# A change to a kernel

A Trainium2 kernel in Tile. Each change is traced through the code before it is run; then its result is given, and at the end why.

## The inputs

From the reference program:

~~~python
D_MODEL = 1024
BATCH = 1
SEQ = 1024
DEPTH = 1
DEC_BATCH = 8
DEC_SEQ = 4
PAST_LEN = 2048
PAGE_SIZE = 128
HEAD_DIM = 64
ATTN_DIM = D_MODEL // 2
N_Q_HEADS = ATTN_DIM // HEAD_DIM
N_KV_HEADS = N_Q_HEADS // 4
KV_DIM = N_KV_HEADS * HEAD_DIM
CONV_DIM = D_MODEL - ATTN_DIM
CONV_GROUPS = CONV_DIM // HEAD_DIM
CONV_WIDTH = 3
WINDOW = 128
ROPE_THETA = 10000.0
IN_PROJ_DIM = ATTN_DIM + 2 * KV_DIM + 3 * CONV_DIM
N_EXPERT_GROUPS = 4
EXPERTS_PER_GROUP = 8
N_EXPERTS = N_EXPERT_GROUPS * EXPERTS_PER_GROUP
TOP_K_IN_GROUP = 2
EXPERT_HIDDEN = D_MODEL // 2
MOE_BLOCK = 128
RMS_EPS = 1e-5
kernel_name = "hybrid_swa_sink_shortconv_hmoe_step"
_drawn_inputs = setup_inputs
def setup_inputs(seed: int = 0) -> dict:
    key = jax.random.key(seed)
    ks = jax.random.split(key, 25)
    f32 = jnp.float32
    keep = min(WINDOW, PAST_LEN)
    d_in = D_MODEL ** -0.5
    def nrm(k, shape, s):
        return jax.random.normal(k, shape, f32) * s
    return {
        "x_prompt": nrm(ks[0], (BATCH, SEQ, D_MODEL), 1.0),
        "x_sample": nrm(ks[1], (DEC_BATCH, DEC_SEQ, D_MODEL), 1.0),
        "cache_k": nrm(ks[2], (DEPTH, DEC_BATCH, keep, N_KV_HEADS, HEAD_DIM), 1.0),
        "cache_v": nrm(ks[3], (DEPTH, DEC_BATCH, keep, N_KV_HEADS, HEAD_DIM), 1.0),
        "state_conv": nrm(ks[4], (DEPTH, DEC_BATCH, CONV_WIDTH - 1, CONV_DIM), 1.0),
        "c_prompt": nrm(ks[5], (BATCH, D_MODEL), 1.0),
        "c_sample": nrm(ks[6], (DEC_BATCH, D_MODEL), 1.0),
        "attn_norm": 1.0 + nrm(ks[7], (DEPTH, D_MODEL), 0.1),
        "ffn_norm": 1.0 + nrm(ks[8], (DEPTH, D_MODEL), 0.1),
        "w_mod": nrm(ks[9], (DEPTH, D_MODEL, 6 * D_MODEL), 0.5 * d_in),
        "b_mod": nrm(ks[10], (DEPTH, 6 * D_MODEL), 0.02),
        "w_in": nrm(ks[11], (DEPTH, D_MODEL, IN_PROJ_DIM), d_in),
        "conv_w": nrm(ks[12], (DEPTH, CONV_WIDTH, CONV_DIM), CONV_WIDTH ** -0.5),
        "attn_sinks": nrm(ks[13], (DEPTH, N_Q_HEADS), 1.0),
        "out_norm_attn": 1.0 + nrm(ks[14], (DEPTH, ATTN_DIM), 0.1),
        "out_norm_conv": 1.0 + nrm(ks[15], (DEPTH, CONV_DIM), 0.1),
        "w_out": nrm(ks[16], (DEPTH, D_MODEL, D_MODEL), d_in),
        "w_group": nrm(ks[17], (DEPTH, D_MODEL, N_EXPERT_GROUPS), d_in),
        "b_group": nrm(ks[18], (DEPTH, N_EXPERT_GROUPS), 0.01),
        "w_expert": nrm(ks[19], (DEPTH, D_MODEL, N_EXPERTS), d_in),
        "b_expert": nrm(ks[20], (DEPTH, N_EXPERTS), 0.01),
        "w_gate": nrm(ks[21], (DEPTH, N_EXPERTS, D_MODEL, EXPERT_HIDDEN), d_in),
        "w_up": nrm(ks[22], (DEPTH, N_EXPERTS, D_MODEL, EXPERT_HIDDEN), d_in),
        "w_down": nrm(ks[23], (DEPTH, N_EXPERTS, EXPERT_HIDDEN, D_MODEL), EXPERT_HIDDEN ** -0.5),
        "final_norm": 1.0 + nrm(ks[24], (D_MODEL,), 0.1),
    }
def setup_inputs(seed=0):
    import zlib
    import numpy as np
    out = dict(_drawn_inputs(seed))
    spreads = {}
    factors = {'attn_sinks': 8.0, 'b_group': 25.54, 'b_expert': 24.888, 'out_norm_attn': 2.772}
    for name, (base, spread) in spreads.items():
        noise = np.random.default_rng([zlib.crc32(name.encode()), seed]).standard_normal(out[name].shape)
        drawn = base * np.exp(spread * noise) if base else spread * noise
        out[name] = __import__('jax').numpy.asarray(drawn.astype(out[name].dtype))
    for name, factor in factors.items():
        out[name] = (out[name] * factor).astype(out[name].dtype)
    return out
~~~

## The kernel

This version passes the check below. Parts that the changes do not touch are left out, as marked.

~~~python
from contextlib import ExitStack
import numpy as np
import concourse.bass as bass
import concourse.tile as tile
from concourse import mybir
from concourse._compat import with_exitstack
F32 = mybir.dt.float32
F32R = mybir.dt.float32r
BF16 = mybir.dt.bfloat16
F16 = mybir.dt.float16
I32 = mybir.dt.int32
AF = mybir.ActivationFunctionType
OP = mybir.AluOpType
AX = mybir.AxisListType
D = 1024
KC = D // 128
NP_ = 1024
NS = 32
NT = NP_ + NS
NB = 9
THIRD = NT // 3
EPS = 1e-5
NE = 32
# ... lines 24 to 31 stand in the diff
W0 = 65
WS, WE, W2, WQ, WN = 1, 8, 1, 1, 2
# ... lines 34 to 40 stand in the diff
    _AT[_n] = (_NC, _w)
    _NC += _w
def shape_constants():
    c = np.zeros((128, _NC), np.float32)
    p = np.arange(128)
    def put(name, v):
        a, w = _AT[name]
        c[:, a:a + w] = np.broadcast_to(np.asarray(v, np.float64).reshape(-1, w), (128, w))
    inv = (10000.0 ** (-(np.arange(32) / 32))).astype(np.float32)
    pos = np.zeros((128, 9), np.float32)
    for b in range(8):
        pos[:, b] = 128 * b + p
    pos[:, 8] = 2048 + p % 4
    ang = (pos[:, :, None] * inv[None, None, :]).astype(np.float32).astype(np.float64)
    put("cos", np.cos(ang).reshape(128, -1))
    put("sin", np.sin(ang).reshape(128, -1))
    j = np.arange(256)[None, :]
    q = p[:, None] + 128
    put("pmask", np.where((j <= q) & (q - j < 128), 0.0, -BIG))
    n, i = (p % 32) // 4, p % 4
    put("sm1", np.where(n[:, None] == np.arange(8)[None], 0.0, -BIG))
    put("sm2", np.where(np.arange(128)[None] >= i[:, None] + 1, 0.0, -BIG))
    m = np.arange(32)[None]
    put("sm3", np.where((m // 4 == n[:, None]) & (m % 4 <= i[:, None]), 0.0, -BIG))
    put("ident", np.eye(128))
    put("tri", p[:, None] < p[None, :])
    put("rev", 31 - np.arange(32))
    put("vtab", p[:, None])
    put("jtab", 128 * np.arange(9))
# ... lines 70 to 76 stand in the diff
@with_exitstack
def tile_kernel(ctx, tc, A, outs, dbg=None, stop=None):
    nc = tc.nc
    PE, ACT, DVE, POOL, SP = nc.tensor, nc.scalar, nc.vector, nc.gpsimd, nc.sync
    ctx.enter_context(tc.manual_schedule())
    y_p, y_s, nk_p, nv_p, ncv_p, nk_s, nv_s, ncv_s = outs
    per = ctx.enter_context(tc.tile_pool(name="per", bufs=1))
    sm = ctx.enter_context(tc.tile_pool(name="sm", bufs=2))
    dram = ctx.enter_context(tc.tile_pool(name="dram", bufs=1, space=bass.MemoryType.DRAM))
    ps = ctx.enter_context(tc.tile_pool(name="ps", bufs=1, space=bass.MemoryType.PSUM))
    def bank(tag, bufs):
        return ps.tile([128, 512], F32, tag=tag, name=tag, bufs=bufs)
    def acc():
        return bank("acc", 4)
# ... lines 91 to 94 left out
    NCL = _AT["iota"][0]
# ... lines 96 to 98 left out
    def C(name):
        a, w = _AT[name]
        return con[:, a:a + w]
    ident = C("ident")
    cos = C("cos").rearrange("p (b d) -> p b d", d=32)
    sin = C("sin").rearrange("p (b d) -> p b d", d=32)
    bo = C("bo").rearrange("p (c m) -> p c m", m=4)
    neghalf = per.tile([128, 8], F32, name="neghalf")
    POOL.memset(neghalf, -0.5)
    modbuf = dram.tile([9, 6 * D], F32, name="modbuf")
    h2buf = dram.tile([NT, D], F32, name="h2buf")
    x1buf = dram.tile([NT, D], F32, name="x1buf")
    ybuf = dram.tile([2 * NT, D], F32, name="ybuf")
    xp = A["x_prompt"][0]
    xs = A["x_sample"].rearrange("n s d -> (n s) d")
    def pb(b):
        return 128 if b < 8 else 32
    def xrows(b):
        return xp[b * 128:(b + 1) * 128, :] if b < 8 else xs
    def toks(b):
        return slice(128 * b, 128 * b + pb(b))
    def third(th):
        return slice(th * THIRD, (th + 1) * THIRD)
    def rstd(ss, n, w, scale, eng=None):
# ... lines 123 to 127 left out
        (eng or POOL).tensor_scalar(tv, ss, scale, EPS, op0=OP.mult, op1=OP.add)
        POOL.tensor_tensor(r[:n, :w], t[:n, :w], neghalf[:n, :w], op=OP.pow)
        return r
    def split(raw, hi, lo, eng=None):
        ACT.activation(hi, raw, AF.Copy)
        (eng or DVE).tensor_tensor(lo, raw, hi.bitcast(F32), op=OP.subtract)
    def passes(o, st_h, st_l, mv_h, mv_l, first, last):
        PE.matmul(o, st_h, mv_h, start=first, stop=False)
        PE.matmul(o, st_h, mv_l, start=False, stop=False)
        PE.matmul(o, st_l, mv_h, start=False, stop=last)
    ET = mybir.EngineType
# ... lines 139 to 143 left out
    def issue():
        if queue:
# ... lines 146 to 149 left out
            key, fn = queue.pop(0)
# ... lines 151 to 155 left out
    mM = ctx.enter_context(tc.tile_pool(name="mM", bufs=1))
    M = mM.tile([128, KC, NT], F32, tag="M", name="M")
    p1 = ctx.enter_context(ExitStack())
    mp = p1.enter_context(tc.tile_pool(name="mp", bufs=1))
    st = mp.tile([128, NT], F32, name="st")
# ... lines 161 to 177 left out
    crow = sp.tile([9, D], F32, tag="cc", name="crow")
# ... lines 179 to 184 left out
    tmp = t0.enter_context(tc.tile_pool(name="tmp", bufs=1))
# ... lines 186 to 199 left out
    sel = tmp.tile([128, 9], F32, name="sel")
    SP.dma_start(sel, A["consts"][:, _AT["sel9"][0]:_AT["sel9"][0] + 9])
    for z in range(2):
        SP.dma_start(bmv[z], bass.AP(tensor=bm_ap.tensor, offset=bm_ap.offset + z * 1024, ap=[[0, 9], [1, 1024]]))
# ... lines 204 to 237 left out
    for _ in range(NRAW):
# ... lines 239 to 249 left out
    xs_t = sp.tile([32, D], F32, tag="cc", name="xs_t")
# ... lines 251 to 286 left out
    def mod_sel(n, mid=None):
# ... lines 288 to 291 left out
        if n < 4:
# ... lines 293 to 297 left out
            dst = (Ssh if n < 2 else Asc)[:, 4 * (n % 2):4 * (n % 2) + 4, :]
            src = t[:, 0:64].rearrange("p (k n) -> p k n", n=16)[:, :, 0:9]
# ... lines 300 to 319 left out
    def wq_split(k, eng=None):
# ... lines 321 to 341 left out
    def qkv_part(b, lo, hi):
# ... lines 343 to 346 left out
        for k in range(lo, hi):
            sh, sl = hTh[:, k, toks(b)], hTl[:, k, toks(b)]
# ... lines 349 to 375 left out
    SP.dma_start(sink, bass.AP(tensor=sk.tensor, offset=sk.offset, ap=[[0, 128], [1, 8]]))
    for hh in range(4):
# ... lines 378 to 404 left out
    def rope(b, qk):
# ... lines 406 to 411 left out
        for half, op in ((0, OP.subtract), (1, OP.add)):
            def src(z, hf, q):
                z = z[:n, 0:512] if q else z[:n, 512:640]
                return z.rearrange("p (g h f d) -> p g h f d", g=2, f=2, d=32)[:, :, :, hf]
            def dst(q):
# ... lines 417 to 422 left out
    def qk_turn(b, qr):
        n = pb(b)
        t = tp()
        for hh in range(4):
            PE.transpose(t[:, hh * 128:hh * 128 + n], qr[:n, hh * 128:(hh + 1) * 128], ident[:n, :n])
        t2_ = tp()
# ... lines 429 to 444 left out
        cw = sp.tile([128, 2, 4, 128], F32R, tag="cc", name="cw")
# ... lines 446 to 499 left out
            t = sp.tile([128, 8, 128], F32R, tag="cc", name="mf")
# ... lines 501 to 506 left out
    at = t1.enter_context(tc.tile_pool(name="at", bufs=1))
# ... lines 508 to 566 left out
            CV = cb["cv"] = at.tile([128, NT], F32, name="cv")
# ... lines 568 to 574 left out
            DVE.tensor_tensor(M[:, 4 + ct, s], o[:, :THIRD], cb["cv"][:, s], op=OP.mult)
# ... lines 576 to 620 left out
        for hh in range(4):
# ... lines 622 to 648 left out
        kc = at.tile([128, 1024], F32, tag="cv", name="kc")
# ... lines 650 to 673 left out
            DVE.scalar_tensor_tensor(s[:, g, 1024:1056], o[:, :32], 0.125, C("sm3"), op0=OP.mult, op1=OP.add)
            yield
        return soft_max(s, sinks, 2)
    def sample_values():
        s = S_.pop("s")
        cv = kvt["cache_v"]
# ... lines 680 to 709 left out
    def att_gen():
        yield from sample_keys()
        prev, z = None, None
        for b in ["s"] + list(range(8)) + [None]:
            if b is not None:
                g = sample_scores() if b == "s" else scores(b)
                n = 0
                while True:
                    try:
                        next(g)
                    except StopIteration as e:
                        nz = e.value
# ... lines 722 to 765 left out
    for i, _ in enumerate(cg, 3):
# ... lines 767 to 795 left out
    x1p = ctx.enter_context(tc.tile_pool(name="x1p", bufs=1))
    fp = t2.enter_context(tc.tile_pool(name="fp", bufs=1))
# ... lines 798 to 802 left out
    GT, DT = {}, {}
    def load_gu(z, e):
        for g, w in enumerate((w_g, w_u)):
            SP.dma_start(GT[z][:, g], w[e].rearrange("(k p) n -> p k n", p=128))
    def load_d(z, e):
# ... lines 808 to 815 left out
    for _ in range(NRAW):
        queue.append(None)
    def wide(t):
        return t.rearrange("p (g k n) -> p g k n", g=2, n=512)
    def drows(z):
        return [t[:, i] for t in DT[z] for i in range(4 // len(DT[z]))]
    def bc_row(dst, src, off, n=128):
        SP.dma_start(dst, bass.AP(tensor=src.tensor, offset=src.offset + off, ap=[[0, n], [1, D]]))
    def seq_rows(dst, off):
        SP.dma_start(dst, bass.AP(tensor=modbuf.tensor, offset=modbuf.offset + 6 * D + off, ap=[[6 * D, 8], [0, 4], [1, D]]))
    OUT = {}
    def out_half(b, half, filler=None):
# ... lines 828 to 832 left out
        for c in range(4):
            if filler:
                filler(c)
            for h in range(2):
                s = slice(h * 512, (h + 1) * 512)
                cc = 4 * half + c
# ... lines 839 to 882 left out
    iota = room_[:, 384:672]
    vf = room_[:, 672:960].rearrange("p (j e) -> p j e", e=32)
# ... lines 885 to 888 left out
    POOL.tensor_copy(row1, C("vtab")[:, 0:1])
    POOL.memset(vf, float(NOTOK))
    tri = per.tile([128, 128], BF16, name="tri")
# ... lines 892 to 898 left out
    rev = C("rev")
    POOL.tensor_copy(tri, C("tri"))
    rows_s = {}
    def sample_rows(step):
# ... lines 903 to 906 left out
        else:
            DVE.scalar_tensor_tensor(rows_s[1], rows_s[1], 1.0, ffn[:32], op0=OP.add, op1=OP.mult)
            rows_s[0] = fp.tile([32, D], F32, tag="ffn", name="row_s0")
            seq_rows(rows_s[0], 2 * D)
    one_, cb, bT = C("tri")[0:1], room_[:, 336:372], room_[:, 372:372 + KC]
    POOL.memset(one_, 1.0)
    SP.dma_start(bT, bass.AP(tensor=modbuf.tensor, offset=modbuf.offset + 3 * D, ap=[[1, 128], [128, KC]]))
    def bias_row(step):
        o = tp()
        if step == 0:
            for k in range(KC):
                PE.matmul(o[0:1, 0:36], bT[:, k:k + 1], wr[:, k], start=k == 0, stop=k == KC - 1)
            DVE.tensor_tensor(cb[0:1], o[0:1, 0:36], br[0:1], op=OP.add)
        else:
            PE.matmul(o[:, 0:36], one_, cb[0:1], start=True, stop=True)
            ACT.copy(cb, o[:, 0:36])
    H2, X1 = {}, {}
    ORD = [0, 1, 2, 3, 4, 5, 6, 8, 7]
    def finish0(b):
        n = pb(b)
        x1 = X1[b] = x1p.tile([128, D], F32, name="x1", bufs=2)
        o = OUT.pop(b)
        for h in range(2):
            s = slice(h * 512, (h + 1) * 512)
            if b < 8:
                ACT.copy(x1[:n, s], o[h][:n])
            else:
                DVE.tensor_tensor(x1[:n, s], o[h][:n], rows_s[0][:n, s], op=OP.mult)
        return x1
    def finish(b, x1):
        n = pb(b)
        x = xr.pop(b)
        if b < 8:
            DVE.tensor_tensor(x1[:n], x1[:n], gate_a[:n], op=OP.mult)
        DVE.tensor_tensor(x1[:n], x1[:n], x[:n], op=OP.add)
        if b < 7:
            SP.dma_start(x1buf[toks(b)], x1[:n])
        ss = sm.tile([128, 1], F32, name="ss", bufs=4)
        ACT.activation(x[:n], x1[:n], AF.Square, accum_out=ss[:n])
        return x1, rstd(ss[:n], n, 1, 1.0 / D)
    def finish2(b, x1, r):
        n = pb(b)
        h2 = fp.tile([128, D], F32, name="h2", bufs=2)
        DVE.scalar_tensor_tensor(h2[:n], x1[:n], r[:n, 0:1], (a_f if b < 8 else rows_s[1])[:n], op0=OP.mult, op1=OP.mult)
        yield
        DVE.tensor_tensor(h2[:n], h2[:n], (b_f if b < 8 else rows_s[2])[:n], op=OP.add)
        (SP if b < 7 else ACT).dma_start(h2buf[toks(b)], h2[:n])
        H2[b] = h2
    LG = {}
    def router(b):
        n = pb(b)
        h2 = H2.pop(b)
        hT = fp.tile([128, KC, 128], F32, tag="h2T", name="h2T", bufs=1)
        ts = [sc(), sc()]
        for h in range(2):
            for k in range(4):
                PE.transpose(ts[h][:, k * 128:k * 128 + n], h2[:n, (4 * h + k) * 128:(4 * h + k + 1) * 128], ident[:n, :n])
            ACT.copy(hT[:, 4 * h:4 * h + 4, :n], ts[h].rearrange("p (k n) -> p k n", n=128)[:, :, :n])
        return hT
    def logits(b, hT):
        n = pb(b)
        o = tp()
        for k in range(KC):
            PE.matmul(o[:n, 0:36], hT[:, k, :n], wr[:, k], start=k == 0, stop=k == KC - 1)
        return o
    def add_bias(b, o):
        n = pb(b)
# ... lines 974 to 978 left out
    turn = {"n": 0}
    def choose(b):
# ... lines 981 to 991 left out
        DVE.tensor_reduce(mx, lg, axis=AX.X, op=OP.max)
        yield
        DVE.scalar_tensor_tensor(t4, lg, mx, r4, op0=OP.is_equal, op1=OP.mult)
        yield
        DVE.tensor_reduce(gi, t4, axis=AX.X, op=OP.max)
        yield
        DVE.tensor_scalar(t4, r4, gi, None, op0=OP.not_equal)
        DVE.tensor_scalar(mx, mx, -1.0, None, op0=OP.mult)
        ex = sm.tile([128, 4], F32, name="rex", bufs=1)
        ACT.activation(ex, lg, AF.Exp, bias=mx, accum_out=se)
# ... lines 1002 to 1018 left out
        DVE.tensor_tensor(d, m2, m1, op=OP.subtract)
        ACT.activation(d, d, AF.Exp)
    def run(g, n=1 << 20):
        for _ in range(n):
            if next(g, "end") == "end":
                return
    def weave(*gs):
        res = [None] * len(gs)
        live = list(enumerate(gs))
# ... lines 1028 to 1036 left out
    def list_mm(mm, first, last, bank=sc):
# ... lines 1038 to 1057 left out
        for i, (ix, oh, _) in enumerate(rt):
# ... lines 1059 to 1062 left out
        for i, (_, oh, _) in enumerate(rt):
# ... lines 1064 to 1069 left out
        DVE.tensor_reduce(q, q8, axis=AX.X, op=OP.add)
        yield
        for i, (ix, _, _) in enumerate(rt):
# ... lines 1073 to 1088 left out
    def weights(b):
        w = RW.pop(b)
        d, se = w[:, 4:5], w[:, 5:6]
        g1, g2 = (gates[:, b, j:j + 1] for j in range(2))
        DVE.scalar_tensor_tensor(g1, d, 1.0, se, op0=OP.add, op1=OP.mult)
        DVE.reciprocal(g1, g1)
        DVE.tensor_tensor(g2, g1, d, op=OP.mult)
    B = lambda p: ORD[p]
    for p in range(NB - 2):
# ... lines 1098 to 1109 left out
        x1 = finish0(b)
        if p:
            hT = router(B(p - 1))
# ... lines 1113 to 1133 left out
    load_d(0, 0)
    def part(g, n):
        for _ in range(n):
# ... lines 1137 to 1141 left out
    def last_rows(b):
        x1, x, o = x1p.tile([128, D], F32, name="x1", bufs=2), xr.pop(b), OUT.pop(b)
        X1[b] = x1
        xa = fp.tile([128, D], F32, tag="h2", name="xa", bufs=2)
        hT = fp.tile([128, KC, 128], F32, tag="h2T", name="h2T", bufs=1)
        ss = sm.tile([128, 2], F32, name="ss2", bufs=1)
        for h in range(2):
            s = slice(h * 512, (h + 1) * 512)
            DVE.tensor_tensor(x1[:, s], o[h], gate_a[:, s], op=OP.mult)
            DVE.tensor_tensor(x1[:, s], x1[:, s], x[:, s], op=OP.add)
            yield
            ACT.activation(x[:, s], x1[:, s], AF.Square, accum_out=ss[:, h:h + 1])
            DVE.tensor_tensor(xa[:, s], x1[:, s], a_f[:, s], op=OP.mult)
            t = sc()
            for k in range(4):
                PE.transpose(t[:, k * 128:(k + 1) * 128], xa[:, (4 * h + k) * 128:(4 * h + k + 1) * 128], ident)
            ACT.copy(hT[:, 4 * h:4 * h + 4], t.rearrange("p (k n) -> p k n", n=128))
            yield
        POOL.tensor_tensor(ss[:, 0:1], ss[:, 0:1], ss[:, 1:2], op=OP.add)
        return logits(b, hT), xa, rstd(ss[:, 0:1], 128, 1, 1.0 / D)
    def last_h2(b, o, xa, r):
        LG[b] = sm.tile([128, 36], F32, name="L", bufs=2)
        DVE.scalar_tensor_tensor(xa, xa, r[:, 0:1], b_f, op0=OP.mult, op1=OP.add)
        ACT.dma_start(h2buf[toks(b)], xa)
        yield
        DVE.scalar_tensor_tensor(LG[b], o[:, 0:36], r[:, 0:1], cb, op0=OP.mult, op1=OP.add)
    b5, b6, b7, b8 = ORD[5:]
    load_xr(b8)
    norm_apply(b8, 1, rxs.pop(b8))
    out_half(b7, 1)
# ... lines 1172 to 1178 stand in the diff
    fin = finish(b7, x1)
    out_half(b8, 1, lambda c: add_bias(b6, logits(b6, hT)) if c == 1 else None)
    waf = wpa.tile([128, 12288], F32, tag="wa", name="gta")
    GT[0], DT[2] = wide(waf[:, 0:8192]), [waf[:, 8192:].rearrange("p (k n) -> p k n", k=4)]
    load_gu(0, 0)
    load_d(2, 2)
    def tail():
        yield from list_part(units, DVE, mm)
        yield from finish2(b7, *fin)
        list_mm(mm, True, False, acc)
# ... lines 1189 to 1197 stand in the diff
    weave(choose(b7), chain(last_h2(b8, *fin8), choose(b8)))
    (units, rt), = weave(place(b6, b7, b8))
    cntp = tp()
    for i, b in enumerate((b6, b7, b8)):
        PE.matmul(cntp[:, 0:32], ones[:pb(b)], rt[i][2][:pb(b)], start=i == 0, stop=False)
    PE.matmul(cntp[:, 0:32], ones, cum, start=False, stop=True)
    cnt = sm.tile([128, 32], F32, name="cnt", bufs=1)
    ACT.copy(cnt, cntp[:, 0:32])
    for u, _ in enumerate(list_part(units, DVE, mm)):
        list_mm(mm, False, u == len(units) - 1)
    o = lm.pop("o")
    DVE.tensor_tensor(vf[:, 0], vf[:, 0], o[:, 0:32], op=OP.add)
    if dbg and "h2" in dbg:
        POOL.dma_start(dbg["h2"], h2buf)
        POOL.dma_start(dbg["x1"], x1buf)
    t2.close()
    if stop == "phase1":
        return
    xp2 = ctx.enter_context(tc.tile_pool(name="xp2", bufs=1))
    e2 = ctx.enter_context(ExitStack())
    ep = e2.enter_context(tc.tile_pool(name="ep", bufs=1))
    GT[1] = wide(ep.tile([128, 8192], F32, name="gte"))
# ... lines 1220 to 1273 stand in the diff
        return nc.values_load(ap, engines=engines, min_val=0, max_val=hi, skip_runtime_bounds_check_because=SURE)
    h2q = h2buf.rearrange("t (q c) -> (t q) c", q=4)
    h2h = h2buf.rearrange("t (q c) -> (t q) c", q=2)
    yq = ybuf.rearrange("t (q c) -> (t q) c", q=4)
    yhh = ybuf.rearrange("t (q c) -> (t q) c", q=2)
    def gather(dst, src, idx, n):
        POOL.indirect_dma_start(out=dst, out_offset=None, in_=src, in_offset=bass.IndirectOffsetOnAxis(ap=idx, axis=0),
                                bounds_check=n - 1, oob_is_err=False)
# ... lines 1282 to 1434 stand in the diff
    def ring_load(p, fn):
        n = follower(p)
        if n is not None:
            with tc.If(LF[n] > 0):
# ... lines 1439 to 1508 stand in the diff
    ys_rows = y_s.rearrange("n s d -> (n s) d")
    order = [8, 7, 0, 1, 2, 3, 4, 5, 6]
    slot = {b: i for i, b in enumerate(order)}
    def x1_of(b):
        return X1[b][:pb(b)]
    for b in order:
        for j in range(2):
            SP.dma_start(Y[slot[b]][j][:pb(b)], ybuf[NT * j + 128 * b:NT * j + 128 * b + pb(b)])
    halves = [slice(512 * h, 512 * h + 512) for h in range(2)]
    DG = {b: drows(1)[i // 4][:, 256 * (i % 4):256 * (i % 4) + 256].rearrange("p (j n) -> p j n", j=2)
          for i, b in enumerate(b for b in order if slot[b] not in AP)}
    for b, dg in DG.items():
        n = pb(b)
        for j in range(2):
            ACT.activation(dg[:n, j, :n], ident[:n, :n], AF.Copy, scale=gates[:n, b, j:j + 1])
    def weigh(b):
        n = pb(b)
        y = [z[:n] for z in Y[slot[b]]]
# ... lines 1527 to 1529 left out
        o = [acc(), acc()]
# ... lines 1531 to 1534 left out
    def combine(b, o):
        n = pb(b)
        x1 = x1_of(b)
# ... lines 1538 to 1545 left out
        POOL.tensor_tensor(x1, x1, o, op=OP.add)
# ... lines 1547 to 1562 left out
        if nx is not None and nx not in DG:
# ... lines 1564 to 1592 left out
    for i, (shape, dtype) in enumerate(_OUTS):
# ... lines 1594 to 1599 left out
~~~

## The check

Each version is built for the chip and then run in the instruction-level simulator with its race detector on. The run must end, and the outputs must be finite and agree with the reference within bounds. A version can fail by a data race, a semaphore race, a deadlock, NaN or inf, wrong values, a read of memory that it has not written, or a refusal by the build. The simulator fills memory that was never written with NaN and refuses most reads of bytes that still belong to an earlier tile. Tile gives a tile its slot at its first write; tiles of one tag take their slots in the order in which the code first writes them, while other ready work may be reordered; a deadlock over slots is found when the kernel is built.

## Change 1, to the kernel above

~~~diff
--- before.py
+++ after.py
@@ -24,8 +24,8 @@
 HID = 512
 RATE = 1.9
 SD = 2
-HVY = 128
-NHS = 48
+HVY = 64
+NHS = 32
 H0 = 2
 AP = (0, 3, 6)
 LAG = 1
@@ -34,7 +34,7 @@
 BIG = 1.0e30
 NOTOK = 4096
 _PIECES = [("ident", 128), ("cos", 9 * 32), ("sin", 9 * 32), ("pmask", 256), ("sm1", 8), ("sm2", 128),
-           ("sm3", 32), ("tri", 128), ("rev", 32), ("vtab", 1), ("jtab", 9), ("q4", 1), ("q2", 1), ("t64", 18), ("bo", 2 * 4), ("iota", 288), ("sel9", 9)]
+           ("sm3", 32), ("tri", 128), ("rev", 32), ("vtab", 1), ("jtab", 9), ("q4", 1), ("q2", 1), ("t128", 9), ("bo", 2 * 4), ("iota", 288), ("sel9", 9)]
 _AT = {}
 _NC = 0
 for _n, _w in _PIECES:
@@ -70,7 +70,7 @@
     put("iota", np.arange(288))
     put("q4", (p // 32)[:, None])
     put("q2", (p // 64)[:, None])
-    put("t64", 64 * (2 * np.arange(9)[None, :] + np.arange(2)[:, None]).reshape(1, 18))
+    put("t128", 128 * np.arange(9)[None, :])
     put("bo", (np.arange(4)[None, None, :] == 2 * np.arange(2)[None, :, None] + (p // 64)[:, None, None]).reshape(128, -1) / 64.0)
     put("sel9", (p % 32)[:, None] == np.arange(9)[None])
     return c
@@ -1172,7 +1172,8 @@
     mm = []
     (units, _), = weave(place(b5))
     mix_split(b8, 1)
-    GT[2] = wide(mM.tile([128, 8192], F32, tag="M", name="rawM"))
+    mrow = mM.tile([128, 8448], F32, tag="M", name="rawM")
+    GT[2], sg = wide(mrow[:, 0:8192]), mrow[:, 8192:8448]
     load_gu(2, 2)
     x1 = finish0(b7)
     hT = router(b6)
@@ -1189,9 +1190,9 @@
         o = logits(b7, router(b7))
         fin8 = yield from last_rows(b8)
         return o, fin8
-    selr = mp.tile([128, 896], F32, tag="st", name="sel")
-    sel, gmr = selr[:, 0:384].rearrange("p (i n) -> p i n", i=3), selr[:, 384:896]
-    for i, (g, a) in enumerate(((4, 0), (2, 0), (2, 64))):
+    selr = mp.tile([128, 1024], F32, tag="st", name="sel")
+    sel, gm2, gm4 = selr[:, 0:256].rearrange("p (i n) -> p i n", i=2), selr[:, 256:768], selr[:, 768:1024]
+    for i, (g, a) in enumerate(((4, 0), (2, 0))):
         POOL.tensor_copy(sel[:, i].rearrange("p (q t) -> p q t", q=g), ident[:, None, a:a + 128 // g].to_broadcast([128, g, 128 // g]))
     _, (o, fin8) = weave(choose(b6), tail())
     add_bias(b7, o)
@@ -1220,54 +1221,50 @@
     load_gu(1, 1)
     def quarters(z):
         return [GT[z][:, g, 2 * i:2 * i + 2].rearrange("p k n -> p (k n)") for g in range(2) for i in range(4)]
-    six, gix = (xp2.tile([128, 3, 32], I32, name=n_) for n_ in ("six", "gix"))
-    isp, iss = (xp2.tile([128, 3, 32], F32, name=n_) for n_ in ("isp", "iss"))
+    six, gix = (xp2.tile([128, 2, 32], I32, name=n_) for n_ in ("six", "gix"))
+    isp, iss = (xp2.tile([128, 2, 32], F32, name=n_) for n_ in ("isp", "iss"))
     isph, issh = (xp2.tile([128, NHS], F32, name=n_) for n_ in ("isph", "issh"))
     sixh, gixh = (xp2.tile([128, NHS], I32, name=n_) for n_ in ("sixh", "gixh"))
-    vt = xp2.tile([128, NHS], F32, name="vt")
-    vtt = xp2.tile([128, NHS], F32, name="vtt")
-    crow_i = xp2.tile([1, 64], I32, name="crow_i")
-    hrow_i = xp2.tile([1, 2 * NHS], I32, name="hrow_i")
-    nh_i = xp2.tile([1, 1], I32, name="nh_i")
-    sl = xp2.tile([128, 4], F32, name="sl")
-    xg = [ep.tile([128, 512], F32, name=f"xg{i}") for i in range(2)]
-    xg1 = [ep.tile([128, 512], F32, name=f"xg1{i}") for i in range(2)]
+    lrow_i = xp2.tile([1, NE], I32, name="lrow_i")
+    hrow_i = xp2.tile([1, 2 * (NHS + 1)], I32, name="hrow_i")
+    cf = xp2.tile([1, H0 + NHS, 2], I32, name="cf")
+    sl = xp2.tile([128, 6], F32, name="sl")
+    xg = ep.tile([128, 512], F32, name="xg")
+    ys = ep.tile([128, 512], F32, name="ys")
+    hT = ep.tile([128, 256], F32, name="hT")
     cc = sp.tile([128, 1024], F32, tag="cc", name="cc")
-    xT1, ys1 = cc[:, 0:512], cc[:, 512:1024]
-    xgh2 = ep.tile([128, 2, 512], F32, name="xgh")
-    xgh = [xgh2[:, i] for i in range(2)]
-    xT, xTh = (ep.tile([128, 512], F32, name=n_) for n_ in ("xT", "xTh"))
-    sg, sgh, hT, hTh_, sg1, hT1 = (ep.tile([128, 256], F32, name=n_) for n_ in ("sg", "sgh", "hT", "hTh_", "sg1", "hT1"))
-    ys = [ep.tile([128, 512], F32, name=f"ys{i}") for i in range(2)]
-    yh2 = ep.tile([128, 2, 512], F32, name="yh")
-    yh = [yh2[:, i] for i in range(2)]
-    Pl, Ph, Yl, Yh = (acc() for _ in range(4))
+    xT, sgh = cc[:, 0:512], cc[:, 512:1024]
+    xgh, yh = (x1p.tile([128, D], F32, tag="x1", name=n_, bufs=2) for n_ in ("xgh", "yh"))
+    gm1 = ep.tile([128, D], F32, name="gm1")
+    xTh = [ep.tile([128, KC, 128], F32R, name=n_) for n_ in ("xTh", "xTl")]
+    cv = [ep.tile([128, 2, 512], F32R, name=f"cv{i}") for i in range(4)]
+    Pl, Yl, Ph0, Ph1 = (acc() for _ in range(4))
     Xl, Hl = (tp() for _ in range(2))
     Xh, Hh = (sc() for _ in range(2))
-    for z in xg + xg1 + [sg]:
+    for z in (xg, sg):
         POOL.memset(z, 0.0)
-    def index_of(v, g, q, sx, gx, pr, sr, w):
-        a, t = vt[:, :w], vtt[:, :w]
-        DVE.tensor_scalar(a, v, float(g), C(q), op0=OP.mult, op1=OP.add)
+    POOL.memset(cf, 0)
+    nz, lt = (sgh[0:1, z:z + 32] for z in (0, 32))
+    ACT.activation(lt, cnt[0:1], AF.Silu)
+    DVE.tensor_scalar(nz, cnt[0:1], 32.5, 1.0, op0=OP.is_gt, op1=OP.add)
+    DVE.tensor_scalar(lt, cnt[0:1], HVY + 0.5, None, op0=OP.is_lt)
+    DVE.scalar_tensor_tensor(lt, cnt[0:1], 0.5, lt, op0=OP.is_gt, op1=OP.mult)
+    ORDER = [2, 0, 1] + list(range(3, NE))
+    DVE.tensor_tensor(cf[:, 0:1, 0], nz[:, 2:3], lt[:, 2:3], op=OP.mult)
+    for i, g in enumerate((4, 2)):
+        PE.matmul(Xl[:, 32 * i:32 * i + 32], sel[:, i], vf[:, 0], start=True, stop=True)
+    def index_rows(v, g, gx, a, t):
+        DVE.tensor_scalar(a, v, float(g), C(f"q{g}"), op0=OP.mult, op1=OP.add)
         DVE.tensor_scalar(t, a, g * NT - 0.5, -float(g * NT), op0=OP.is_gt, op1=OP.mult)
+        DVE.tensor_tensor(gx, a, t, op=OP.add)
+    def index_rest(g, sx, pr, sr, a, t):
         DVE.tensor_copy(sx, a)
         DVE.tensor_tensor(a, a, t, op=OP.add)
-        DVE.tensor_copy(gx, a)
         DVE.tensor_scalar(pr, a, g * NP_ - 0.5, None, op0=OP.is_lt)
         DVE.tensor_scalar(sr, a, g * NP_ - 0.5, None, op0=OP.is_gt)
-    nz, lt = (xp2.tile([1, 32], F32, name=n_) for n_ in ("nz", "lt"))
-    ACT.activation(lt, cnt[0:1], AF.Silu)
-    DVE.tensor_scalar(nz, cnt[0:1], 32.5, 1.0, op0=OP.is_gt, op1=OP.add)
-    DVE.scalar_tensor_tensor(nz, cnt[0:1], 64.5, nz, op0=OP.is_gt, op1=OP.add)
-    DVE.tensor_scalar(lt, cnt[0:1], HVY + 0.5, None, op0=OP.is_lt)
-    DVE.scalar_tensor_tensor(lt, cnt[0:1], 0.5, lt, op0=OP.is_gt, op1=OP.mult)
-    DVE.tensor_copy(crow_i[:, 32:64], lt)
-    DVE.tensor_tensor(crow_i[:, 0:32], nz, lt, op=OP.mult)
-    for i, g in enumerate((4, 2, 2)):
-        PE.matmul(Xl[:, 32 * i:32 * i + 32], sel[:, i], vf[:, 0], start=True, stop=True)
-    for i, g in enumerate((4, 2, 2)):
-        index_of(Xl[:, 32 * i:32 * i + 32], g, f"q{g}", six[:, i], gix[:, i], isp[:, i], iss[:, i], 32)
-    DVE.tensor_tensor(vf[:, 1:], vf[:, 1:], o[:, 32:288].rearrange("p (j e) -> p j e", e=32), op=OP.add)
+    at4 = [[sgh[:, 128 + 64 * i + z:160 + 64 * i + z] for z in (0, 32)] for i in range(2)]
+    for i, g in enumerate((4, 2)):
+        index_rows(Xl[:, 32 * i:32 * i + 32], g, gix[:, i], *at4[i])
     SURE = "a count of comparisons"
     LE = (ET.PE, ET.Activation, ET.DVE, ET.Pool)
     def value(ap, engines, hi):
@@ -1282,153 +1279,180 @@
     def scatter(dst, src, idx, n):
         POOL.indirect_dma_start(out=dst, out_offset=bass.IndirectOffsetOnAxis(ap=idx, axis=0), in_=src, in_offset=None,
                                 bounds_check=n - 1, oob_is_err=False)
-    PAR = {p: i % 2 for i, p in enumerate([2, 0, 1] + list(range(3, NE)))}
-    def l_gather(p):
-        c = value(crow_i[0:1, p:p + 1], (ET.Pool,), 3)
+    def l_gather(i):
+        if i >= NE:
+            return
+        p = ORDER[i]
+        c = value(cf[0:1, i:i + 1, 0], (ET.Pool,), 2)
         with tc.If(c > 1) as two:
-            gather(xg[PAR[p]], h2h, gix[:, 1, p:p + 1], 2 * NT)
-            with tc.If(c > 2):
-                gather(xg1[PAR[p]], h2h, gix[:, 2, p:p + 1], 2 * NT)
+            gather(xg, h2h, gix[:, 1, p:p + 1], 2 * NT)
         with two.Else():
-            gather(xg[PAR[p]][:, 0:256], h2q, gix[:, 0, p:p + 1], 4 * NT)
-    def h_gather(s):
-        if s < NHS:
-            gather(xgh[s % 2], h2h, gixh[:, s:s + 1], 2 * NT)
-    gm = {2: gmr, 4: xp2.tile([128, 256], F32, name="gm4")}
+            gather(xg[:, 0:256], h2q, gix[:, 0, p:p + 1], 4 * NT)
+    def h_gather(i):
+        if H0 <= i < H0 + NHS:
+            f = value(cf[0:1, i:i + 1, 1], (ET.Pool,), 1)
+            with tc.If(f > 0):
+                gather(xgh, h2buf, gixh[:, i - H0:i - H0 + 1], NT)
+    gm = {2: gm2, 4: gm4}
+    bc_row(gm1, modbuf, 5 * D)
     for G in (2, 4):
         m, w = 128 // G, 1024 // G
         for q in range(G):
             SP.dma_start(gm[G][m * q:m * q + m], bass.AP(tensor=modbuf.tensor, offset=modbuf.offset + 5 * D + w * q, ap=[[0, m], [1, w]]))
-    def gated(y, G, p_, s_):
-        w = 1024 // G
-        DVE.scalar_tensor_tensor(y[:, 0:w], gm[G], p_, s_.to_broadcast([128, w]), op0=OP.mult, op1=OP.add)
-    def turn_x(X, x, dst, eng):
-        for c in range(4):
+    def gated(y, g, p_, s_):
+        w = g.shape[1]
+        DVE.scalar_tensor_tensor(y[:, 0:w], g, p_, s_.to_broadcast([128, w]), op0=OP.mult, op1=OP.add)
+    def turn(X, x, n):
+        for c in range(n):
             PE.transpose(X[:, 128 * c:128 * c + 128], x[:, 128 * c:128 * c + 128], ident)
-        eng(dst, X)
-    def l_prep(p):
-        c = value(crow_i[0:1, p:p + 1], LE, 3)
-        turn_x(Xl, xg[PAR[p]], xT, ACT.copy)
-        return c
-    def h_xt(s):
-        if s < NHS:
-            turn_x(Xh, xgh[s % 2], xTh, DVE.tensor_copy)
-    def gate_up(P, x, gt, G):
+    def l_prep(i):
+        c, f = None, None
+        if H0 <= i:
+            _, (c, f) = nc.values_load_multi_w_load_instructions(cf[0:1, i, 0:2], engines=LE, min_val=0, max_val=2,
+                                                                 skip_runtime_bounds_check_because=SURE)
+        elif i < NE:
+            c = value(cf[0:1, i:i + 1, 0], LE, 2)
+        if i < NE:
+            turn(Xl, xg, 4)
+            ACT.copy(xT, Xl)
+        return c, f
+    def gate_up(gt, G):
         m, w = 128 // G, 512 // G
         for k in range(KC):
             q, c = divmod(k, 8 // G)
             for j in range(G):
-                PE.matmul(P[m * j:m * j + m, 0:2 * w].rearrange("p (g n) -> p g n", g=2), x[:, 128 * c + m * q:128 * c + m * q + m],
+                PE.matmul(Pl[m * j:m * j + m, 0:2 * w].rearrange("p (g n) -> p g n", g=2), xT[:, 128 * c + m * q:128 * c + m * q + m],
                           gt[:, :, k, w * j:w * j + w], start=k == 0, stop=k == KC - 1)
-    def silu(P, s, w):
-        ACT.activation(s, P[:, 0:w], AF.Silu)
-        DVE.tensor_tensor(s, s, P[:, w:2 * w], op=OP.mult)
-    def down(Y, h, dt, G):
-        m, w = 128 // G, 1024 // G
-        for i in range(4):
-            j, hh = divmod(i, 4 // G)
+        ACT.activation(sg[:, 0:w], Pl[:, 0:w], AF.Silu)
+        DVE.tensor_tensor(sg[:, 0:w], sg[:, 0:w], Pl[:, w:2 * w], op=OP.mult)
+    def down(dt, G, p):
+        m, w, i = 128 // G, 1024 // G, 1 if G == 2 else 0
+        gated(ys, gm[G], isp[:, i, p:p + 1], iss[:, i, p:p + 1])
+        for z in range(4):
+            j, hh = divmod(z, 4 // G)
             for q in range(G):
-                PE.matmul(Y[m * q:m * q + m, 0:w], h[:, 128 * hh + m * j:128 * hh + m * j + m], dt[i][:, w * q:w * q + w],
-                          start=i == 0, stop=i == 3)
+                PE.matmul(Yl[m * q:m * q + m, 0:w], hT[:, 128 * hh + m * j:128 * hh + m * j + m], dt[z][:, w * q:w * q + w],
+                          start=z == 0, stop=z == 3)
+        DVE.tensor_tensor(ys[:, 0:w], Yl[:, 0:w], ys[:, 0:w], op=OP.mult)
+        scatter(yhh if G == 2 else yq, ys[:, 0:w], six[:, i, p:p + 1], 2 * G * NT)
     def sized(c, fn):
         with tc.If(c > 1) as two:
             fn(2)
         with two.Else():
             with tc.If(c > 0):
                 fn(4)
-    def l_gu(c, z, p):
-        def fn(G):
-            gate_up(Pl, xT, GT[z], G)
-            silu(Pl, sg[:, 0:512 // G], 512 // G)
-            if G == 2:
-                with tc.If(c > 2):
-                    turn_x(Xl, xg1[PAR[p]], xT1, DVE.tensor_copy)
-                    gate_up(Pl, xT1, GT[z], 2)
-                    silu(Pl, sg1, 256)
-        sized(c, fn)
-    def turn_h(H, s, h, eng):
-        for c in range(2):
-            PE.transpose(H[:, 128 * c:128 * c + 128], s[:, 128 * c:128 * c + 128], ident)
-        eng(h, H[:, 0:256])
-    def finish_unit(h, dt, Y, y, G, pr, sr, put):
-        w = 1024 // G
-        gated(y, G, pr, sr)
-        down(Y, h, dt, G)
-        DVE.tensor_tensor(y[:, 0:w], Y[:, 0:w], y[:, 0:w], op=OP.mult)
-        put(y[:, 0:w])
-    def l_down(c, z, p):
-        def fn(G):
-            dst, i = (yhh, 1) if G == 2 else (yq, 0)
-            finish_unit(hT, drows(z), Yl, ys[PAR[p]], G, isp[:, i, p:p + 1], iss[:, i, p:p + 1], lambda y: scatter(dst, y, six[:, i, p:p + 1], 2 * G * NT))
-            if G == 2:
-                with tc.If(c > 2):
-                    turn_h(Hl, sg1, hT1, ACT.copy)
-                    finish_unit(hT1, drows(z), Yl, ys1, 2, isp[:, 2, p:p + 1], iss[:, 2, p:p + 1], lambda y: scatter(yhh, y, six[:, 2, p:p + 1], 4 * NT))
-        sized(c, fn)
+    def conv(n, src):
+        split(src, cv[n][:, 0], cv[n][:, 1])
+    def h_piece(n):
+        k, g = divmod(n, 2)
+        conv(n % 4, GT[2][:, g, k])
+    def d_piece(n):
+        conv(n % 3, drows(2)[n // 2][:, 512 * (n % 2):512 * (n % 2) + 512])
+    def h_prep():
+        for h, X in enumerate((Xh, Hh)):
+            turn(X, xgh[:, 512 * h:512 * h + 512], 4)
+        for h, X in enumerate((Xh, Hh)):
+            split(X, *(z[:, 4 * h:4 * h + 4].rearrange("p k n -> p (k n)") for z in xTh))
+        for n in range(4):
+            h_piece(n)
     def h_gu():
-        gate_up(Ph, xTh, GT[2], 2)
-        silu(Ph, sgh, 256)
+        for k in range(KC):
+            xh, xl = (z[:, k] for z in xTh)
+            cs = [cv[(2 * k + g) % 4] for g in range(2)]
+            P = Ph0, Ph1
+            for g in range(2):
+                for z in range(2):
+                    PE.matmul(P[g], xh, cs[g][:, z], start=k == 0 and z == 0, stop=False)
+            for g in range(2):
+                PE.matmul(P[g], xl, cs[g][:, 0], start=False, stop=k == KC - 1)
+            if k < KC - 2:
+                for g in range(2):
+                    h_piece(2 * k + 4 + g)
+        ACT.activation(sgh, Ph0, AF.Silu)
+        DVE.tensor_tensor(sgh, sgh, Ph1, op=OP.mult)
+        for n in range(3):
+            d_piece(n)
+    def h_turn():
+        turn(Hh, sgh, 4)
+        conv(3, Hh)
     def h_down(s):
-        h_gather(s + 2)
-        turn_h(Hh, sgh, hTh_, ACT.copy)
-        h_xt(s + 1)
-        finish_unit(hTh_, drows(2), Yh, yh[s % 2], 2, isph[:, s:s + 1], issh[:, s:s + 1], lambda y: scatter(yhh, y, sixh[:, s:s + 1], 4 * NT))
+        gated(yh, gm1, isph[:, s:s + 1], issh[:, s:s + 1])
+        for n in range(8):
+            i, h = divmod(n, 2)
+            passes((Ph0, Ph1)[h], *(cv[3][:, z, 128 * i:128 * i + 128] for z in range(2)), cv[n % 3][:, 0], cv[n % 3][:, 1], i == 0, i == 3)
+            if n < 5:
+                d_piece(n + 3)
+        for h, P in enumerate((Ph0, Ph1)):
+            y = yh[:, 512 * h:512 * h + 512]
+            DVE.tensor_tensor(y, P, y, op=OP.mult)
+        scatter(ybuf, yh, sixh[:, s:s + 1], 2 * NT)
     def h_list():
-        pair, room = yh2.rearrange("p a b -> p (a b)"), xTh
-        valid = xgh2.rearrange("p a b -> p (a b)")[:, 0:576].rearrange("p (j e) -> p j e", e=32)
+        valid = xgh[:, 0:288].rearrange("p (j e) -> p j e", e=32)
         rank = valid[0:1]
-        first = pair[0:1, 0:576].rearrange("p (j e) -> p j e", e=32)
-        pq = pair.rearrange("p (a b) -> p a b", b=32)
-        hv, hu, ex, oe, t, t2_ = (room[:, 32 * z:32 * z + 32] for z in range(6))
+        first = yh[0:1, 0:288].rearrange("p (j e) -> p j e", e=32)
+        pq = yh.rearrange("p (a b) -> p a b", b=32)
+        hv, hu, ex, oe, t, t2_ = (sgh[:, 32 * z:32 * z + 32] for z in range(6))
         slot_id = C("vtab")[:, 0:1]
         io = iota[:, 0:32]
+        t128 = C("t128")
+        r, n0 = sl[:, 2:3], sl[0:1, 3:4]
         DVE.tensor_scalar(hv, cnt, HVY + 0.5, None, op0=OP.is_gt)
-        DVE.tensor_tensor(valid, cnt[:, None, :].to_broadcast([128, 18, 32]), C("t64")[:, :, None].to_broadcast([128, 18, 32]), op=OP.is_gt)
-        DVE.tensor_tensor(valid, valid, hv[:, None, :].to_broadcast([128, 18, 32]), op=OP.mult)
+        DVE.tensor_tensor(valid, cnt[:, None, :].to_broadcast([128, 9, 32]), t128[:, :, None].to_broadcast([128, 9, 32]), op=OP.is_gt)
+        DVE.tensor_tensor(valid, valid, hv[:, None, :].to_broadcast([128, 9, 32]), op=OP.mult)
         DVE.tensor_reduce(hu, valid.rearrange("p j e -> p e j"), axis=AX.X, op=OP.add)
         DVE.tensor_tensor(pq, io[:, None, :].to_broadcast([128, 32, 32]), io[:, :, None].to_broadcast([128, 32, 32]), op=OP.is_lt)
         yield
         DVE.tensor_tensor(pq, pq, hu[:, None, :].to_broadcast([128, 32, 32]), op=OP.mult)
         DVE.tensor_reduce(ex, pq, axis=AX.X, op=OP.add)
         DVE.tensor_tensor(oe, ex, hu, op=OP.add)
-        DVE.tensor_copy(nh_i, oe[0:1, 31:32])
-        DVE.scalar_tensor_tensor(first, C("t64")[0:1, :, None].to_broadcast([1, 18, 32]), 1.0 / 64.0,
-                                 ex[0:1, None, :].to_broadcast([1, 18, 32]), op0=OP.mult, op1=OP.add)
-        DVE.scalar_tensor_tensor(rank, first, 1.0, rank, op0=OP.add, op1=OP.mult)
-        DVE.tensor_scalar(t, ex, slot_id, None, op0=OP.is_le)
-        DVE.scalar_tensor_tensor(t, oe, slot_id, t, op0=OP.is_gt, op1=OP.mult)
+        DVE.tensor_scalar(r, oe[:, 31:32], 1.0, None, op0=OP.max)
+        DVE.reciprocal(r, r)
+        DVE.tensor_scalar(r, r, float(NE - H0), 1.0, op0=OP.mult, op1=OP.max)
+        DVE.scalar_tensor_tensor(first, t128[0:1, :, None].to_broadcast([1, 9, 32]), 1.0 / 128.0,
+                                 ex[0:1, None, :].to_broadcast([1, 9, 32]), op0=OP.mult, op1=OP.add)
+        DVE.tensor_scalar(first, first, r[0:1], 1.0 + 1e-3, op0=OP.mult, op1=OP.add)
+        DVE.tensor_tensor(rank, first, rank, op=OP.mult)
+        DVE.tensor_scalar(t2_, ex, -1.0, r, op0=OP.add, op1=OP.mult)
+        DVE.tensor_scalar(t2_, t2_, 1.0 + 1e-3, 0.5, op0=OP.add, op1=OP.max)
+        DVE.tensor_scalar(t, t2_, slot_id, None, op0=OP.is_ge)
+        DVE.tensor_scalar(t2_, t2_, -1.0, slot_id, op0=OP.add, op1=OP.is_ge)
+        DVE.tensor_tensor(t, t, t2_, op=OP.subtract)
+        DVE.scalar_tensor_tensor(t, hu, 0.5, t, op0=OP.is_gt, op1=OP.mult, accum_out=sl[:, 1:2])
         DVE.scalar_tensor_tensor(t2_, t, 1.0, io, op0=OP.mult, op1=OP.mult, accum_out=sl[:, 0:1])
-        DVE.scalar_tensor_tensor(t, ex, slot_id, t, op0=OP.is_equal, op1=OP.mult, accum_out=sl[:, 1:2])
         yield
+        n = NHS + 1
         for i in range(2):
-            PE.transpose(Ph[0:1, NHS * i:NHS * i + NHS], sl[:NHS, i:i + 1], ident[:NHS, :NHS])
+            PE.transpose(Ph0[0:1, n * i:n * i + n], sl[:n, i:i + 1], ident[:n, :n])
         chunk = lambda z, c: z[:, 3 * c:3 * c + 3].rearrange("p j e -> p (j e)")
         for c in range(3):
             PE.transpose(Xh[0:96, 128 * c:128 * c + 128], chunk(vf, c), ident)
-        for c in range(6):
+        for c in range(3):
             PE.transpose(Xh[0:96, 384 + c:385 + c], chunk(rank, c), ident[0:1, 0:1])
-        vT = pair[0:96, 0:768].rearrange("p (c z q t) -> p c z q t", c=3, z=2, q=2)
-        rT, at = pair[0:96, 768:774], room[0:96, 192:192 + 6 * NHS].rearrange("p (c s) -> p c s", c=6)
-        DVE.tensor_copy(hrow_i, Ph[0:1, 0:2 * NHS])
+        vT, rT, one = yh[0:96, 0:384], yh[0:96, 384:387], yh[0:96, 388:389]
+        a1 = sgh[0:96, 192:192 + 3 * n].rearrange("p (c s) -> p c s", c=3)
+        at = sgh[0:96, 320:320 + 3 * NHS].rearrange("p (c s) -> p c s", c=3)
+        DVE.tensor_copy(hrow_i, Ph0[0:1, 0:2 * n])
+        DVE.tensor_scalar(n0, hrow_i[:, 0:1], 2.0, None, op0=OP.not_equal)
+        DVE.tensor_tensor(hrow_i[:, n:n + 1], hrow_i[:, n:n + 1], n0, op=OP.mult)
+        DVE.tensor_copy(vT, Xh[0:96, 0:384])
+        DVE.tensor_copy(rT, Xh[0:96, 384:387])
+        DVE.memset(one, 1.0)
+        DVE.tensor_tensor(a1, rT[:, :, None].to_broadcast([96, 3, n]), iota[0:96, None, 1:n + 1].to_broadcast([96, 3, n]), op=OP.is_ge)
+        DVE.tensor_tensor(at, a1[:, :, 0:NHS], a1[:, :, 1:n], op=OP.subtract)
+        yield
         for c in range(3):
-            DVE.tensor_copy(vT[:, c], Xh[0:96, 128 * c:128 * c + 128].rearrange("p (z t) -> p z t", z=2)[:, :, None, :].to_broadcast([96, 2, 2, 64]))
-        DVE.tensor_copy(rT, Xh[0:96, 384:390])
-        DVE.tensor_tensor(at, iota[0:96, None, 1:NHS + 1].to_broadcast([96, 6, NHS]), rT[:, :, None].to_broadcast([96, 6, NHS]), op=OP.is_equal)
+            PE.matmul(Ph0[:, 0:NHS], vT[:, 128 * c:128 * c + 128], at[:, c], start=c == 0, stop=c == 2)
+        for c in range(3):
+            PE.matmul(Ph1[0:1, 0:NHS], one, at[:, c], start=c == 0, stop=c == 2)
+        a, t = (sgh[:, z:z + NHS] for z in (0, 32))
+        DVE.tensor_copy(cf[:, H0:, 1], Ph1[0:1, 0:NHS])
+        DVE.tensor_copy(a, Ph0[:, 0:NHS])
+        DVE.tensor_scalar(t, a, NT - 0.5, -float(NT), op0=OP.is_gt, op1=OP.mult)
+        DVE.tensor_tensor(gixh, a, t, op=OP.add)
+        index_rest(1, sixh, isph, issh, a, t)
         yield
-        for c in range(6):
-            z, k = divmod(c, 3)
-            PE.matmul(Ph[:, 0:NHS], vT[:, k, z].rearrange("p q t -> p (q t)"), at[:, c], start=c == 0, stop=c == 5)
-        index_of(Ph[:, 0:NHS], 2, "q2", sixh, gixh, isph, issh, NHS)
-        yield
-    hl = h_list()
-    l_gather(2)
-    l_gather(0)
-    run(hl, 1)
-    C_ = {2: l_prep(2)}
-    run(hl, 2)
-    for b in (b5, b6, b7, b8):
-        weights(b)
-    ORDER = [2, 0, 1] + list(range(3, NE))
+    LF, HF = {}, {}
+    NEXT = {}
     def follower(p):
         n = p + 3 if p < 2 else p + 2
         return n if p != 2 and n < NE else None
@@ -1439,70 +1463,73 @@
                 fn(slot_of(n), n)
     def slot_of(p):
         return p if p < 3 else (p - 3) % 2
-    LF, HF = {}, {}
-    def heavy_flags(s):
-        if s < NHS:
-            HF[s] = value(hrow_i[0:1, NHS + s:NHS + s + 1], (ET.SP,), 1)
+    def heavy_flag(s):
+        n = NHS + 1
+        HF[s] = value(hrow_i[0:1, n + s + 1:n + s + 2], (ET.SP,), 1)
     def heavy_load(s, fn):
-        if s >= NHS:
-            return
         with tc.If(HF[s] > 0):
-            fn(2, nc.values_load(hrow_i[0:1, s:s + 1], engines=(ET.SP,), min_val=0, max_val=NE - 1))
-    nh = None
-    for i, p in enumerate(ORDER):
-        z, s, c = slot_of(p), i - H0, C_.pop(p)
-        if follower(p) is not None:
-            LF[follower(p)] = value(crow_i[0:1, 32 + follower(p):33 + follower(p)], (ET.SP,), 1)
+            fn(2, nc.values_load(hrow_i[0:1, s + 1:s + 2], engines=(ET.SP,), min_val=0, max_val=NE - 1))
+    l_gather(0)
+    for (a, b), z in (((0, 2), slice(1, 3)), ((3, NE), slice(3, NE))):
+        DVE.tensor_tensor(cf[:, z, 0], nz[:, a:b], lt[:, a:b], op=OP.mult)
+    DVE.tensor_copy(lrow_i, lt)
+    for i, g in enumerate((4, 2)):
+        index_rest(g, six[:, i], isp[:, i], iss[:, i], *at4[i])
+    DVE.tensor_tensor(vf[:, 1:], vf[:, 1:], o[:, 32:288].rearrange("p (j e) -> p j e", e=32), op=OP.add)
+    hl = h_list()
+    run(hl, 1)
+    now = l_prep(0)
+    l_gather(1)
+    run(hl, 2)
+    for b in (b5, b6, b7, b8):
+        weights(b)
+    for i in range(H0 + NHS):
+        (c, f), s, p = now, i - H0, ORDER[i] if i < NE else None
+        z = slot_of(p) if i < NE else None
+        if i < NE and follower(p) is not None:
+            LF[follower(p)] = value(lrow_i[0:1, follower(p):follower(p) + 1], (ET.SP,), 1)
         if s >= 0:
-            with tc.If(nh > s):
+            with tc.If(f > 0):
                 h_gu()
-            heavy_flags(s + 1)
-            heavy_load(s + 1, load_gu)
-        l_gu(c, z, p)
+            heavy_flag(s)
+            heavy_load(s, load_gu)
+        if i < NE:
+            sized(c, lambda G: gate_up(GT[z], G))
+            ring_load(p, load_gu)
         if i == 0:
-            run(hl, 1)
-            nh = value(nh_i, LE, NHS)
-            h_gather(0)
-            h_gather(1)
-            heavy_flags(0)
-            heavy_load(0, load_gu)
+            run(hl)
+            h_gather(H0)
+            heavy_flag(-1)
+            heavy_load(-1, load_gu)
+            heavy_load(-1, load_d)
         if s >= 0:
-            with tc.If(nh > s):
+            with tc.If(f > 0):
+                h_turn()
+        if i < NE:
+            turn(Hl, sg, 2)
+            DVE.tensor_copy(hT, Hl[:, 0:256])
+        now = l_prep(i + 1) if i + 1 < H0 + NHS else (None, None)
+        l_gather(i + 2)
+        if s >= 0:
+            with tc.If(f > 0):
                 h_down(s)
-            heavy_load(s + 1, load_d)
-        ring_load(p, load_gu)
+            heavy_load(s, load_d)
         if p == 30:
             X1.update(enumerate(quarters(1)[0:7]))
             gate_s = quarters(1)[7]
             for b in range(7):
                 SP.dma_start(X1[b], x1buf[toks(b)])
             seq_rows(gate_s[:32], 5 * D)
-        if i + 2 < NE:
-            l_gather(ORDER[i + 2])
-        if i == 1:
-            h_xt(0)
-        turn_h(Hl, sg, hT, DVE.tensor_copy)
-        if i + 1 < NE:
-            C_[ORDER[i + 1]] = l_prep(ORDER[i + 1])
-        l_down(c, z, p)
-        ring_load(p, load_d)
-        if i == 0:
-            heavy_load(0, load_d)
+        if now[1] is not None:
+            with tc.If(now[1] > 0):
+                h_prep()
+            h_gather(i + 2)
+        if i < NE:
+            sized(c, lambda G: down(drows(z), G, p))
+            ring_load(p, load_d)
         if p == 30:
             fn_row = drows(1)[3]
             bc_row(fn_row, A["final_norm"], 0)
-    def later(s):
-        if s == NHS:
-            return
-        with tc.If(nl > s):
-            h_gu()
-            heavy_flags(s + 1)
-            heavy_load(s + 1, load_gu)
-            h_down(s)
-            heavy_load(s + 1, load_d)
-            later(s + 1)
-    nl = value(nh_i, mybir.ALL_ENGINES, NHS)
-    later(NE - H0)
     Y4 = quarters(2) + quarters(0) + drows(2)
     Y = [Y4[2 * b:2 * b + 2] for b in range(NB)]
     y_rows = y_p[0]
~~~

### Trace

1. Hunks, in order.
- Constants: `HVY` 64, `NHS` 32; `t64` (18 columns) becomes `t128` (9).
- `mrow` [128, 8448] under tag "M" holds `GT[2]` and `sg`.
- `selr` under tag "st" grows to 1024 columns: `sel`, `gm2`, `gm4`.
- Expert set-up: new `cf`, `lrow_i`, `cv`, `xTh` (F32R), `gm1`; `xT`, `sgh` in `cc`; `xgh`, `yh` under tag "x1" with `bufs=2`; the four `acc()` tiles are `Pl, Yl, Ph0, Ph1`.
- Gathers, `l_prep`, `gate_up`, `down` rewritten; heavy path in F32R (`h_prep`, `h_gu`, `h_turn`, `h_down`); `h_list` spreads units over slots.
- Main loop: 34 trips driven by `cf`; `later` is removed.

2. Shared tags. M was 8 × 1056 = 8448 floats, and `mrow` is 8448. `st` was 1056 floats, and `selr` is 1024. Both fit their slots.

3. Space in `ep`, beside `gte`. Before: 2048 + 1024 + 1024 + 1536 + 1024 + 1024 = 7680 floats. After: `xg` 512, `ys` 512, `hT` 256, `gm1` 1024, `xTh` 2048, `cv` 4096 = 8448 floats. That is 3072 bytes more per partition. `xp2` loses `gm4` (1024 bytes) and several small tiles. The net growth is under 2 KiB; the total cannot be formed from the printed lines.

4. Tag "x1": who holds the two slots? `ORD[5:]` gives b5 = 5, b6 = 6, b7 = 8, b8 = 7. `finish0` writes `x1 = X1[b] = x1p.tile([128, D], F32, name="x1", bufs=2)`. The default tag is the name, so the tag is "x1". The last two tiles written are `X1[8]` in `finish0(b7)` and `X1[7]` in `last_rows(b8)`. One sits in each slot.

5. When are they released? `finish` saves a block only under `if b < 7: SP.dma_start(x1buf[toks(b)], x1[:n])`. At `p == 30`, `X1.update(enumerate(quarters(1)[0:7]))` replaces keys 0 to 6 only, and the reload is `for b in range(7)`. `order = [8, 7, 0, ...]` includes both blocks. `combine` takes `x1 = x1_of(b)`, which is `X1[b][:pb(b)]`, and adds into it, for block 8 by `POOL.tensor_tensor(x1, x1, o, op=OP.add)`. Both tiles therefore have an accessor in the final combine. The pool `x1p` is entered on `ctx`, so `t2.close()` leaves it open.

6. The new tiles. `xgh, yh = (x1p.tile([128, D], F32, tag="x1", name=n_, bufs=2) ...)` are in the same pool and tag. The first write of `xgh` comes at `run(hl, 1)`: `DVE.tensor_tensor(valid, cnt[:, None, :]...)` with `valid = xgh[:, 0:288]`. The first write of `yh` is the `is_lt` into `pq`, in the same segment. Neither is under a `tc.If`. `X1[8]` and `X1[7]` hold both slots, and `xgh` and `yh` each need one.

7. Can the combine run first and free the slots? For block 8, `o` is formed from `y = [z[:n] for z in Y[slot[b]]]`, loaded by `SP.dma_start(Y[slot[b]][j][:pb(b)], ybuf[...])`. That load reads `ybuf` after `scatter(ybuf, yh, sixh[:, s:s + 1], 2 * NT)` in `h_down`. The scatter reads `yh` and `sixh`. `sixh` comes from `index_rest(1, sixh, ...)`, fed by `at`, `rT`, `rank`, and `rank = valid[0:1]` lies in `xgh`. The destination adds a second chain: `Y[0]` and `Y[1]` are `quarters(2)[0:4]`, bytes of `GT[2]` that `h_piece` reads under flags `cf[:, H0:, 1]`, also derived from `rank`. The lines forming `o` from `y` are left out; the printed `weigh` names `Y[slot[b]]` as its data.

8. The cycle. The write of `xgh` awaits the release of `X1[8]` or `X1[7]`. Either release awaits that block's `combine`. The combine awaits the load from `ybuf`, the load awaits the scatters, and the scatters await the write of `xgh`. The same loop holds for `yh`. No reordering breaks it, because every link after the slot is a data dependence. It is independent of the input values and is found when the kernel is built.

9. First writes of the other new names. `POOL.memset(cf, 0)` covers all 34 × 2 entries; column 0 is then set for i = 0, 1:3 and 3:32, and entries 32 and 33 stay 0. `xg` and `sg` are cleared by `POOL.memset(z, 0.0)` before `turn` reads all their columns. `gm1` is written by `bc_row`, `gm2` and `gm4` by the SP loop. `nz` reads `cnt` and `lt` is written before use. No unwritten read appears.

10. Reuse of `sgh`. `nz`, `lt` take columns 0:64 of partition 0; `at4` takes 128:160, 160:192, 192:224, 224:256. `h_list` overwrites 0:192 with `hv` to `t2_`. The readers `DVE.tensor_tensor(cf[:, z, 0], ...)`, `DVE.tensor_copy(lrow_i, lt)` and `index_rest` all stand before `hl = h_list()`. `a1` spans 192:291 and `at` 320:416, disjoint.

11. Heavy indices. With n = 33, `hrow_i` has 66 columns. `heavy_flag(-1)` reads column 33 and `heavy_flag(31)` column 65; `heavy_load(31)` reads column 32. All are in range. `vf` has 9 rows, three chunks of 96 partitions, matching `rank`.

12. PSUM. `Ph0` and `Ph1` are separate banks. In `h_gu`, `start=k == 0 and z == 0` fires once per bank. In `h_down`, n = 0 and n = 1 have i = 0 and start `Ph0` and `Ph1`. The Trainium skill, "PSUM — Partial Sum Buffer", states that a starting matmul clears the written-bits of its own bank only, so the two groups are independent.

13. The `cv` ring. `h_prep` fills pieces 0 to 3. At k = 0 the matmuls read `cv[0]`, `cv[1]`, then pieces 4 and 5 overwrite them. At k = 5 pieces 14 and 15 go to `cv[2]`, `cv[3]`, read at k = 7. `d_piece` uses `cv[0..2]`, and `conv(3, Hh)` keeps the hidden rows in `cv[3]`. At n = 4 piece 7 goes to `cv[1]`, read at n = 7. The ring is consistent.

14. Engine legality. `split` reads PSUM on ACT and DVE, with one PSUM input on DVE (`raw`) and `hi` in SBUF. POOL touches no PSUM in the new lines.

15. Weighing. The slot cycle of steps 4 to 8 is certain on every schedule and arises at build time. A lack of SBUF space from step 3 is only possible, and a value error in the slot spreading would come later. The forecast is a deadlock over the two "x1" slots.

Verdict before the run: it deadlocks (chance of passing: 10 in 100).

### Result

The version deadlocked.

~~~text
DeadlockException: Deadlock detected!
Tile xgh_5270 (needed by I-5333, InstTensorTensor from kernel.py::1400) is waiting for a slot of tag 'x1' of pool 'x1p' (bufs=2); all of that tag's slots are held by x1_4929, x1_5049.
If the tiles on a line above must be live at the same time, raise bufs= for their tag or give some of them another tag.
  line 1623, in kernel: with _tile.TileContext(nc) as tc:
~~~

## Trying a fix

Steps 4 to 8 found this. `xgh_5270` is the `xgh` of step 6, waiting at its first write, an `InstTensorTensor`; `x1_4929` and `x1_5049` are likely `X1[8]` and `X1[7]` holding both slots. A repair must end both holds before `h_list` and refill the blocks afterwards. Spilling them through `x1buf` adds no SBUF.

~~~diff
--- before.py
+++ after.py
@@ -940,6 +940,5 @@
             DVE.tensor_tensor(x1[:n], x1[:n], gate_a[:n], op=OP.mult)
         DVE.tensor_tensor(x1[:n], x1[:n], x[:n], op=OP.add)
-        if b < 7:
-            SP.dma_start(x1buf[toks(b)], x1[:n])
+        (SP if b < 7 else ACT).dma_start(x1buf[toks(b)], x1[:n])
         ss = sm.tile([128, 1], F32, name="ss", bufs=4)
         ACT.activation(x[:n], x1[:n], AF.Square, accum_out=ss[:n])
@@ -1158,4 +1157,5 @@
             ACT.copy(hT[:, 4 * h:4 * h + 4], t.rearrange("p (k n) -> p k n", n=128))
             yield
+        ACT.dma_start(x1buf[toks(b)], x1)
         POOL.tensor_tensor(ss[:, 0:1], ss[:, 0:1], ss[:, 1:2], op=OP.add)
         return logits(b, hT), xa, rstd(ss[:, 0:1], 128, 1, 1.0 / D)
@@ -1537,4 +1537,7 @@
     order = [8, 7, 0, 1, 2, 3, 4, 5, 6]
     slot = {b: i for i, b in enumerate(order)}
+    for b in (8, 7):
+        X1[b] = x1p.tile([128, D], F32, tag="x1", name="x1", bufs=2)
+        SP.dma_start(X1[b][:pb(b)], x1buf[toks(b)])
     def x1_of(b):
         return X1[b][:pb(b)]
~~~

The old tiles end at their stores and phase-one readers, so `xgh` and `yh` can take the slots; fresh tiles for blocks 8 and 7 follow the last heavy unit, before `combine`. `x1buf` has `NT` rows, enough for both. No SBUF is added, yet the change's own growth remains unproved. A left-out early reader, or a fault in the F32R path that the deadlock hid, could still fail it. Passing is more likely than not. Chance of passing: 70 in 100.

The patched version passed the check.

The run confirms that both "x1" slots come free for `xgh` and `yh`, and that blocks 8 and 7 return through `x1buf` with values within bounds; the patched version was not run on a chip. The patch cures the fault and keeps the whole change. It gives up keeping the two blocks in SBUF: two stores and two reloads are added, and the reloads wait for slots that `xgh` and `yh` leave. The try said that a repair must end both holds before `h_list`. That is too strict, since the message also allows a larger `bufs=` or another tag for some of the tiles, which would need room in SBUF.

## Why change 1 failed

The rule comes from the check's terms and the message: a tile takes its slot at its first write, and with both slots of its tag held it waits until a holder's last accessor is done. Here both holders still have an accessor, `combine`, that depends on what the waiting tile produces.

The holding lines also stand in the earlier passing kernel. There `xgh2` and `yh2` came from `ep`, so neither asked for a slot of tag "x1".

On a chip. The build stops while the instructions are being ordered, so no program exists and nothing reaches a chip.

The trace in hindsight. The forecast was right, by the right cause. Steps 4 to 8 decided it, and step 6 named the write of `valid` into `xgh`, the tile and instruction kind the message reports. Step 7 rested partly on left-out lines of `weigh` and `combine` and said so; the deadlock agrees with it, but the message does not name that link. The space doubt of step 3 is settled by the patched version, which keeps the change's allocations, takes its new tiles from the same two slots, and builds. That version also leaves the lines of steps 9 to 14 unchanged and passes in the simulator. The second wait, for `yh`, was not shown by itself: the message names only `xgh`, and the patch frees both slots at once.

To carry over. When a change places a new tile under an existing tag, list the tiles of that tag that can still hold a slot and find each one's last accessor, including reads through a dictionary such as `X1`. If no slot can come free because each such accessor must wait for the new tile, as where it depends on data that tile produces, the build deadlocks over the slot.
